# A change to a kernel

A Trainium2 kernel in raw Bass. Each change is traced through the code before it is run; then its result is given, and at the end why.

## The inputs

From the reference program:

~~~python
D_MODEL = 1024
BATCH = 1
SEQ = 512
DEPTH = 2
DEC_BATCH = 8
DEC_SEQ = 1
PAST_LEN = 4096
PAGE_SIZE = 128
N_EVEN = (DEPTH + 1) // 2
N_ODD = DEPTH // 2
CHUNK = 64
CONV_W = 4
EPS = 1e-6
DN_HEADS = 4
DN_DK = 128
DN_DV = 128
DN_QK = DN_HEADS * DN_DK
DN_V = DN_HEADS * DN_DV
DN_CONV_DIM = 2 * DN_QK + DN_V
SSM_HEADS = 8
SSM_P = 64
SSM_INNER = SSM_HEADS * SSM_P
SSM_GROUPS = 2
SSM_N = 128
SSM_CONV_DIM = SSM_INNER + 2 * SSM_GROUPS * SSM_N
MIX_EVEN = DN_V + SSM_INNER
IN_EVEN = DN_CONV_DIM + 2 * DN_HEADS + DN_V + SSM_INNER + SSM_CONV_DIM + SSM_HEADS
GLA_HEADS = 4
GLA_DK = 128
GLA_DV = 256
GLA_K = GLA_HEADS * GLA_DK
GLA_V = GLA_HEADS * GLA_DV
GLA_LR = 16
GLA_NORMALIZER = 16.0
IN_ODD = 2 * GLA_K + 2 * GLA_V + GLA_LR
PEER_HEADS = 8
PEER_DQ = 256
PEER_NKEYS = 128
PEER_TOPK = 16
PEER_N = PEER_NKEYS * PEER_NKEYS
PEER_BLOCK = 256
kernel_name = "hybrid_gdn_ssd_gla_peer_step"
~~~

The reference program's inputs, by name, type and shape:

~~~text
x_prompt: float32 [1, 512, 1024]
x_sample: float32 [8, 1, 1024]
state_dn_conv: float32 [1, 8, 3, 1536]
state_dn: float32 [1, 8, 4, 128, 128]
state_ssm_conv: float32 [1, 8, 3, 1024]
state_ssm: float32 [1, 8, 8, 64, 128]
state_gla: float32 [1, 8, 4, 128, 256]
ln_mix: float32 [2, 1024]
ln_ffn: float32 [2, 1024]
ln_final: float32 [1024]
w_in_even: float32 [1, 1024, 3600]
w_out_even: float32 [1, 1024, 1024]
dn_conv_w: float32 [1, 4, 1536]
dn_a_log: float32 [1, 4]
dn_dt_bias: float32 [1, 4]
dn_norm_w: float32 [1, 128]
ssm_conv_w: float32 [1, 4, 1024]
ssm_conv_b: float32 [1, 1024]
ssm_a_log: float32 [1, 8]
ssm_dt_bias: float32 [1, 8]
ssm_d: float32 [1, 8]
ssm_norm_w: float32 [1, 512]
w_in_odd: float32 [1, 1024, 3088]
gla_w_gate2: float32 [1, 16, 512]
gla_b_gate: float32 [1, 512]
gla_norm_w: float32 [1, 256]
w_out_odd: float32 [1, 1024, 1024]
peer_w_q: float32 [2, 1024, 2048]
peer_keys1: float32 [2, 8, 128, 128]
peer_keys2: float32 [2, 8, 128, 128]
peer_u: float32 [2, 16384, 1024]
peer_v: float32 [2, 16384, 1024]
~~~

## The kernel

This version passes the check below. Parts that the changes do not touch are left out, as marked.

~~~python
import concourse.bass as bass
from concourse import mybir
from contextlib import ExitStack
P = 128
D = 1024
KD = D // P
NP_TOK = 512
NS_TOK = 8
T = 520
EPS = 1e-6
NKEY = 128
TOPK = 16
PH = 8
NEXP = NKEY * NKEY
NPICK = PH * TOPK
RING = 7
SMALL = 8
DIAGS = 4
WSLOTS = 3
STEPS = 138
LEVELS = 7
GC = 32
BIG = 1e30
IDENT, ONES, CAUSAL, STRICT, LEVEL0 = 0, 1, 2, 3, 4
GLAMASK = LEVEL0 + LEVELS
NMASK = GLAMASK + 1
NLOADS = 12
GEMMS = [("even_in", 28), ("even_out", 8), ("query0", 16), ("odd_in", 24), ("odd_out", 8), ("query1", 16)]
BLOCKS = dict(GEMMS)
BASE = {name: sum(b for _, b in GEMMS[:k]) for k, (name, _) in enumerate(GEMMS)}
NBLOCKS = sum(BLOCKS.values())
S = 4
PAIR_AT = (0, 256)
PAIR_N = (256, 264)
MAXN = 264
TILE_AT = (0, 128, 256, 384, 512)
ROWS = (P, P, P, P, NS_TOK)
ORDER = [(name, p) for names in (("even_in", "even_out", "query0"), ("odd_in", "odd_out", "query1"))
         for p in range(2) for name in names]
FIRST_BLOCK = {k: sum(BLOCKS[n] for n, _ in ORDER[:i]) for i, k in enumerate(ORDER)}
UNITS = [(L, t) for L in range(2) for t in (0, 1, S, 2, 3)]
COUNT = [NS_TOK if t == S else NPICK for _, t in UNITS]
FIRST = [sum(COUNT[:u]) for u in range(len(UNITS) + 1)]
ASIDE = [t != S and u < 8 and k % 4 == 2 for u, (_, t) in enumerate(UNITS) for k in range(COUNT[u])]
SUMMED = [sum(ASIDE[:g]) for g in range(len(ASIDE) + 1)]
TURNED = [g - n for g, n in enumerate(SUMMED)]
HAS_ASIDE = [any(ASIDE[FIRST[u]:FIRST[u + 1]]) for u in range(len(UNITS))]
HSLOT = (0, 1, 0, 1, 2)
BEFORE = {u: [v for v in range(u) if HSLOT[UNITS[v][1]] == HSLOT[UNITS[u][1]]][-1:] for u in range(len(UNITS))}
END = 1 << 30
EVEN_B, ODD_A, ODD_B = 0, 260, 521
RATE = 6
LEAD = 2
TOPK_AT = [(-1, 1, -1), (0, 5, 127), (209, 6, 255), (221, 6, 263), (264, 5, 391),
           (423, 3, 519), (521, 5, 647), (723, 6, 775), (735, 6, 783), (785, 3, 911)]
def even_slot(p, off):
    return min(EVEN_B + off, FIRST[2] - 1) if p else -1
def odd_slot(p, off):
    return min(ODD_B + off, FIRST[7] - 1) if p else min(ODD_A + off, FIRST[5] - 1)
def topk_slot(u, off):
    at, _, limit = TOPK_AT[u]
    return -1 if u == 0 else min(at + off, limit)
def step_off(u, i):
    return 5 + i // TOPK_AT[u][1]
def done_off(j):
    return (KD * j + KD - 1) // RATE
E_NORM, E_IN, E_GATE, E_L2, E_SCAN, E_SCAN_LEN = 0, 8, 46, 52, 56, 37
E_SAMPLE, E_MIX, E_OUT, E_QUERY = 130, 162, 169, 186
O_NORM, O_IN, O_GK, O_SCAN, O_SCAN_LEN = 0, 13, 46, 54, 18
O_SAMPLE = 90
O_MIX, O_OUT, O_QUERY = (91, 130), (99, 138), (116, 155)
class Strand:
    def __init__(self, work):
        self.work = work
        self.slot = next(work, END)
    def upto(self, now):
        while self.slot <= now:
            self.slot = next(self.work, END)
def build_program(nc, io):
    f32, u32 = mybir.dt.float32, mybir.dt.uint32
    ALU = mybir.AluOpType
    ACT = mybir.ActivationFunctionType
    X = mybir.AxisListType.X
    with ExitStack() as ctx:
        def sb(name, shape, dt=f32):
            return ctx.enter_context(nc.sbuf_tensor(name, shape, dt))
        sems = {}
        def sem(name):
            if name not in sems:
                sems[name] = ctx.enter_context(nc.semaphore(name))
            return sems[name]
        xT = sb("xT", [P, KD, T])
        wring = sb("wring", [P, WSLOTS, KD, P])
        masks = sb("masks", [P, NMASK, P])
        ln = sb("ln", [P, 5, KD])
        iota = sb("iota", [P, TOPK])
        oneh = sb("oneh", [P, NS_TOK * NS_TOK])
        eps = sb("eps", [P, 4])
        conv_w = sb("conv_w", [P, 20, 4])
        conv_b = sb("conv_b", [P, 20])
        small_w = sb("small_w", [P, KD, 16])
        glr_w = sb("glr_w", [P, KD, 16])
        small_b = sb("small_b", [P, 16])
        a_log = sb("a_log", [P, 12])
        head_w = sb("head_w", [P, 16])
        gate2 = sb("gate2", [17, 512])
        pack = sb("pack", [P, 144])
        ps = ctx.enter_context(nc.psum_tensor("ps", [P, 8, 512], f32))
        ident = masks[:, IDENT, :]
        ones = masks[:, ONES, :]
        causal = masks[:, CAUSAL, :]
        def mask4(k):
            return masks[:, k:k + 1, :].to_broadcast([P, 4, P])
        def bank4(bank):
            return ps[:, bank, :].rearrange("p (h i) -> p h i", h=4)
        ring = sb("ring", [P, RING, 2 * D])
        htok = sb("htok", [P, 3, D])
        otok = sb("otok", [P, D])
        diag = sb("diag", [P, DIAGS, P])
        picked = sb("picked", [P, 2, NPICK], u32)
        gates = sb("gates", [P, 2, NPICK])
        ids = sb("ids", [P, 2, NPICK])
        tail_gate = sb("tail_gate", [P, NS_TOK])
        tail_pick = sb("tail_pick", [P, NS_TOK], u32)
        pre = sb("pre", [P, SMALL])
        act_v = sb("act_v", [P, SMALL])
        gated = sb("gated", [P, SMALL])
        hT = sb("hT", [P, KD, MAXN])
        state = sb("state", [P, 1024])
        s_dn = state[:, 0:512].rearrange("p (h c) -> p h c", h=4)
        s_ssm = state[:, 512:1024]
        s_gla = state[:, :].rearrange("p (h c) -> p h c", h=4)
        KEEP = 8912
        keep = sb("keep", [P, KEEP])
        SCRATCH = 11400
        scratch = sb("scratch", [P, SCRATCH])
        class Region:
            def __init__(self, of, size, at=0):
                self.of, self.at, self.end = of, at, size
            def take(self, *shape, dt=f32):
                n = 1
                for x in shape:
                    n *= x
                v = self.of[:, self.at:self.at + n]
                self.at += n
                assert self.at <= self.end, (self.at, self.end)
                if dt != f32:
                    v = v.bitcast(dt)
                if len(shape) == 2:
                    v = v.rearrange("p (a b) -> p a b", a=shape[0])
                if len(shape) == 3:
                    v = v.rearrange("p (a b c) -> p a b c", a=shape[0], b=shape[1])
                return v
        ev = Region(keep, KEEP)
        conv = ev.take(20, MAXN)
        gz = ev.take(8, MAXN)
        hist = ev.take(20, 3)
        tail_c = ev.take(3, 20)
        g_raw = ev.take(5, 16)
        g_abs = ev.take(5, 16)
        g_sp = ev.take(5, 16)
        g12 = ev.take(5, 12)
        beta = ev.take(5, 4)
        neg_a = ev.take(12)
        norm_at = ev.at
        stage = ev.take(2, MAXN + 3)
        x_new = ev.take(20, NS_TOK)
        sc = Region(scratch, SCRATCH)
        dec = sc.take(12, P)
        erow = sc.take(12, P)
        (nmat, qkt, kbt, kout, vb, pmat, xmat, vt, qi, xd, xo) = [sc.take(4, P) for _ in range(11)]
        kb, wt, vn = vt, vt, xmat
        nl = sc.take(4, 512)
        btk = sc.take(2, P)
        eend = sc.take(12)
        gct = sc.take(12)
        egc = sc.take(12)
        b_e = sc.take(4)
        xd8, xo8 = [v.rearrange("p b (a c) -> p (b a) c", a=2) for v in (xd, xo)]
        cv = Region(scratch, SCRATCH)
        buf_c = cv.take(3, 20, NS_TOK)
        new_c = cv.take(3, 20, NS_TOK)
        acc_c = cv.take(20, NS_TOK)
        tmp_c = cv.take(20, NS_TOK)
        sq8 = Region(scratch, SCRATCH, 9000).take(8, MAXN)
        sm = Region(scratch, 9000)
        sm_dn = sm.take(32, P)
        sm_ssm = sm.take(NS_TOK, 512)
        sm_r = sm.take(4, NS_TOK)
        sm_xd = sm.take(4, NS_TOK)
        sm_val = sm.take(24)
        sm_diag = sm.take(NS_TOK, 24)
        sm_bc = sm.take(NS_TOK, 24)
        od = Region(keep, KEEP)
        oproj = od.take(24, MAXN)
        glrT = od.take(MAXN)
        gk = od.take(2, 512)
        assert od.at <= norm_at
        nm = Region(keep, KEEP, norm_at)
        nsq = nm.take(2, MAXN)
        nacc = nm.take(MAXN)
        nrt = nm.take(MAXN)
        ok = Region(scratch, SCRATCH)
        (bt, dm, dl, e_q, e_k, e_b, kc, ko, gatt, qt, kt, qb) = [ok.take(4, P) for _ in range(12)]
        vtok = ok.take(8, P)
        gk2 = ok.take(2, 512)
        sm_a = ok.take(4, NS_TOK)
        sm_a2 = ok.take(4, NS_TOK)
        sm_q = ok.take(4, NS_TOK)
        og = Region(scratch, SCRATCH)
        sm_gla = [og.take(8, 256) for _ in range(2)]
        o_sq = og.take(8, MAXN)
        o_r = og.take(4, MAXN)
        assert og.at <= ok.at - 96
        tk = Region(scratch, SCRATCH)
        query = tk.take(2 * PH, MAXN)
        keys = tk.take(2 * PH, NKEY)
        score = tk.take(2 * PH, NKEY)
        eq = score.rearrange("p a b -> p (a b)").rearrange("p (h c) -> p h c", h=PH)
        cand_at = tk.at
        cand = tk.take(PH, TOPK * TOPK)
        late = Region(scratch, tk.at, cand_at)
        posu = late.take(PH, TOPK, dt=u32)
        posf = late.take(PH, TOPK)
        diff = late.take(PH, TOPK)
        ssum = late.take(PH)
        topv = tk.take(2 * PH, TOPK)
        topi = tk.take(2 * PH, TOPK, dt=u32)
        topf = tk.take(2 * PH, TOPK)
        bests = tk.take(PH, TOPK)
        bestj = tk.take(PH, TOPK, dt=u32)
        zq = Region(scratch, tk.at, cand_at).take(2 * PH, P)
        zq_own = scratch[:, cand_at:cand_at + 2 * PH * (P + NS_TOK)]\
            .rearrange("p (k c) -> p k c", c=P + NS_TOK)[:, :, 0:NS_TOK]
        sk = Region(scratch, cand_at, cand_at - 2 * PH * NKEY)
        s_score = sk.take(NKEY)
        s_top = sk.take(2 * TOPK)
        s_topi = sk.take(TOPK, dt=u32)
        s_side = sk.take(2, 2, TOPK)
        s_cand = sk.take(TOPK, TOPK)
        s_eq = sk.take(TOPK, TOPK)
        s_best = sk.take(TOPK)
        s_bestj = sk.take(TOPK, dt=u32)
        s_diff = sk.take(TOPK)
# ... lines 245 to 254 left out
        FINAL = ((0, 256, 7, 792), (256, 128, 9, 916), (384, 136, 10, END - 1))
        def norm_no(k, p):
            return 8 + p if k == 4 else 4 * (k // 2) + 2 * p + k % 2
        def norm_cols(k, p):
            return FINAL[p][0:2] if k == 4 else (PAIR_AT[p], PAIR_N[p])
        def norm_slot(k, p):
            if k == 4:
                return lambda off: FINAL[p][3] + off if p < 2 else END - 1
            if k < 2:
                base = E_NORM if k == 0 else E_OUT
                return lambda off: even_slot(p, base + off)
            base = O_NORM if k == 2 else O_OUT[p]
            return lambda off: odd_slot(p, base + off)
        def square_off(k, c):
            return c if k % 2 == 0 else done_off(c) + 1
        def even_scan(n):
            return lambda off: even_slot(n // 2, E_SCAN + E_SCAN_LEN * (n % 2) + off)
        def odd_scan(n):
            return lambda off: odd_slot(n // 2, O_SCAN + O_SCAN_LEN * (n % 2) + off)
# ... lines 274 to 294 left out
        def _(pool):
            LAG = RING
            def even(p):
                def at(off):
                    return even_slot(p, off + LAG)
# ... lines 300 to 336 left out
                def at(off):
                    return odd_slot(p, off + LAG)
# ... lines 339 to 360 left out
            def mixers():
                for layer in (even, odd):
                    for p in range(2):
                        yield from layer(p)
                for p in range(3):
                    yield norm_slot(4, p)(20 + LAG)
                    pool.wait_ge(sem("h_ready"), norm_no(4, p) + 1)
                    c0, n = norm_cols(4, p)
                    pool.dma_start(io["o_y"][:, :, c0:c0 + n], y_out[p]).then_inc(sem("y_stored"), 16)
# ... lines 370 to 372 left out
            front.upto(-1)
            for u, (L, t) in enumerate(UNITS):
                if t == S:
                    pool.wait_ge(sem("tail_chosen"), L + 1)
                else:
                    pool.wait_ge(sem("chosen"), u + 1)
                for k in range(COUNT[u]):
                    g = FIRST[u] + k
                    index = tail_pick[:, k:k + 1] if t == S else picked[:, HSLOT[t], k:k + 1]
                    if g >= RING and ASIDE[g - RING]:
                        pool.wait_ge(sem("side_done"), SUMMED[g - RING + 1])
                    elif g >= RING:
                        pool.wait_ge(sem("v_done"), TURNED[g - RING + 1])
# ... lines 386 to 397 left out
        def _(pe):
            def mm(out, lhsT, rhs, start=True, stop=True):
                return pe.matmul(out, lhsT, rhs, start=start, stop=stop)
            def norm(k, p):
                n = norm_cols(k, p)[1]
                yield norm_slot(k, p)(square_off(k, KD - 1) + 1)
                pe.wait_ge(sem("squares_added"), (norm_no(k, p) + 1) * KD)
                mm(ps[:, 2, 0:n], ones, nacc[:, 0:n]).then_inc(sem("ssq_ready"), 1)
# ... lines 406 to 424 left out
                def col(b):
                    return conv[:, b, at:at + P]
# ... lines 427 to 524 left out
            ROW_BANK = (2, 3, 6, 7)
            def sample_even():
                def slot(off):
                    return even_slot(1, E_SAMPLE + off)
# ... lines 529 to 661 left out
                def slot(off):
                    return odd_slot(1, O_SAMPLE + off)
# ... lines 664 to 722 left out
            def mixers():
                pe.wait_ge(sem("params"), 16 * NLOADS)
                for layer in (even, odd):
                    for p in range(2):
                        yield from layer(p)
                for p in range(3):
                    yield from norm(4, p)
            def choice():
                for u, (L, t) in enumerate(UNITS):
                    rows, p = ROWS[t], t >= 2
                    at = TILE_AT[t] - PAIR_AT[p]
# ... lines 734 to 739 left out
                    if t == 3:
                        pe.wait_ge(sem("dotted"), FIRST[u - 1])
                    if t == 2:
                        pe.wait_ge(sem("tail_chosen"), L + 1)
# ... lines 744 to 769 left out
            def spread(L, b):
                if b >= 2:
                    pe.wait_ge(sem("dotted"), FIRST[5 * L + 2] + b - 1)
                for h in range(2):
                    last = mm(ps[:, 4 + 2 * (b % 2) + h, :], ident[0:NS_TOK, b:b + 1].to_broadcast([NS_TOK, P]),
                              htok[0:NS_TOK, 2, 512 * h:512 * h + 512])
                last.then_inc(sem("spread"), 1)
            front, choose = Strand(mixers()), Strand(choice())
            front.upto(-1)
            choose.upto(-1)
            for u, (L, t) in enumerate(UNITS):
                if t == S:
                    pe.wait_ge(sem("tail_chosen"), L + 1)
                    pe.wait_ge(sem("htok_ready"), u + 2)
                    spread(L, 0)
                    spread(L, 1)
                front.upto(FIRST[u] + LEAD - 1)
                choose.upto(FIRST[u] + LEAD - 1)
                if u:
                    pe.wait_ge(sem("added"), u)
                for k in range(COUNT[u]):
                    g = FIRST[u] + k
                    if not ASIDE[g]:
                        pe.wait_ge(sem("weighed"), TURNED[g + 1])
                        d = TURNED[g] % DIAGS
                        for h in range(2):
                            if t == S:
                                out, weight = ps[0:NS_TOK, h, :], diag[:, d, 0:NS_TOK]
                            else:
                                out, weight = ps[:, h, :], diag[:, d, :]
                            last = mm(out, weight, ring[:, g % RING, D + 512 * h:D + 512 * h + 512], k == 0, k == COUNT[u] - 1)
                        last.then_inc(sem("v_done"), 1)
                    if t == S and k + 2 < NS_TOK:
                        spread(L, k + 2)
                    if k < COUNT[u] - 1:
                        front.upto(min(g + LEAD, FIRST[u + 1] - 1))
                        choose.upto(min(g + LEAD, FIRST[u + 1] - 1))
                pe.wait_ge(sem("otok_ready"), u + 1)
                rows = ROWS[t]
# ... lines 809 to 814 left out
        def _(act):
            def f(out, in_, func, **k):
                return act.activation(out, in_, func, **k)
            def square(k, p, c):
                c0, n = norm_cols(k, p)
                q = norm_no(k, p)
                if k == 4:
                    act.wait_ge(sem("added"), FINAL[p][2])
                elif k % 2:
                    act.wait_ge(sem("gemm_free"), FIRST_BLOCK[("even_out", "odd_out")[k // 2], p] + c + 1)
                elif k:
                    act.wait_ge(sem("added"), (2, 5)[p])
                if q * KD + c > 1:
                    act.wait_ge(sem("squares_added"), q * KD + c - 1)
                f(nsq[:, c % 2, 0:n], xT[:, c, c0:c0 + n], ACT.Square).then_inc(sem("squares_ready"), 1)
            def root(k, p):
                n = norm_cols(k, p)[1]
                act.wait_ge(sem("ssq_ready"), norm_no(k, p) + 1)
                f(nrt[:, 0:n], ps[:, 2, 0:n], ACT.Sqrt, scale=1.0 / D, bias=eps[:, 0:1]).then_inc(sem("root_ready"), 1)
            def norm(k, p):
                slot = norm_slot(k, p)
                for c in range(KD):
                    yield slot(square_off(k, c))
                    square(k, p, c)
                yield slot(square_off(k, KD - 1) + 2)
                root(k, p)
            def copy(name, p, j, dst):
                b = FIRST_BLOCK[name, p] + j
                act.wait_ge(sem("gemm_done"), b + 1)
                f(dst, ps[:, 2 + b % 2, 0:PAIR_N[p]], ACT.Copy).then_inc(sem("gemm_free"), 1)
            def query_copies(L, p, slot, off):
                for j in range(2 * PH):
                    yield slot(p, off + done_off(j) + 1)
                    if p and j == 0:
                        for name, count in ((("even_stored", 64),), (("gla_chunk_stored0", 32), ("gla_chunk_stored1", 32)))[L]:
                            act.wait_ge(sem(name), count)
                    copy(f"query{L}", p, j, query[:, j, 0:PAIR_N[p]])
            def roots(count, out, in_, scale, e):
                act.wait_ge(sem("sums_ready"), count)
                f(out, in_, ACT.Sqrt, scale=scale, bias=eps[:, e:e + 1]).then_inc(sem("roots_ready"), 1)
# ... lines 855 to 871 left out
            def even(p):
                n = PAIR_N[p]
                yield from norm(0, p)
                for j in range(28):
# ... lines 876 to 880 left out
                    else:
                        copy("even_in", p, j, gz[:, j - 20, 0:n])
                    if j % 4 == 1 and 4 < j < 24:
                        i = j // 4 - 1
                        act.wait_ge(sem("conv_done"), 20 * p + 4 * i + 4)
# ... lines 886 to 932 left out
            def scan_odd(n):
                slot = odd_scan(n)
                yield slot(1)
                act.wait_ge(sem("dm_ready"), n + 1)
                f(e_q, dm, ACT.Exp)
                f(e_k, dm, ACT.Exp, scale=-1.0)
                f(e_b, bt, ACT.Exp)
                f(dl, dl, ACT.Exp).then_inc(sem("exps_ready"), 1)
                yield slot(3)
                act.wait_ge(sem("v_mm"), n + 1)
                f(vtok, ps[:, 3:5, :].rearrange("p b (v i) -> p (b v) i", v=4), ACT.Copy).then_inc(sem("vtok_ready"), 1)
# ... lines 944 to 981 left out
            def mixers():
                act.wait_ge(sem("params"), 16 * NLOADS)
                act.wait_ge(sem("eps_ready"), 1)
                for layer in (even, odd):
                    for p in range(2):
                        yield from layer(p)
                for p in range(3):
                    yield from norm(4, p)
            def choice():
                for u, (L, t) in enumerate(UNITS):
                    rows = ROWS[t]
                    if t == S:
# ... lines 994 to 1006 left out
                    for v in BEFORE[u]:
                        act.wait_ge(sem("dotted"), FIRST[v + 1])
                    f(htok[0:rows, HSLOT[t], :].rearrange("p (b i) -> p b i", b=2), ps[0:rows, 4:6, :], ACT.Copy)\
                        .then_inc(sem("htok_ready"), 1)
# ... lines 1011 to 1016 left out
            choose.upto(-1)
            for u, (L, t) in enumerate(UNITS):
                for k in range(COUNT[u]):
                    g = FIRST[u] + k
                    s = g % SMALL
                    act.wait_ge(sem("dotted"), g + 1)
# ... lines 1023 to 1025 left out
                    f(gated[:, s:s + 1], act_v[:, s:s + 1], ACT.Copy, scale=gate).then_inc(sem("gated"), 1)
                    if not ASIDE[g]:
                        act.wait_ge(sem("gated"), g + 1)
                        d = TURNED[g]
# ... lines 1030 to 1037 left out
                    choose.upto(g)
                if HAS_ASIDE[u]:
                    continue
                act.wait_ge(sem("v_done"), TURNED[FIRST[u + 1]])
                if u:
                    act.wait_ge(sem("out_mm"), u)
# ... lines 1044 to 1047 left out
        def _(dve):
            tt, stt, tsc, cp = dve.tensor_tensor, dve.scalar_tensor_tensor, dve.tensor_scalar, dve.tensor_copy
            SUB, ADD, MUL = ALU.subtract, ALU.add, ALU.mult
            scale = float(P) ** -0.5
            def signal(name):
                dve.drain()
                dve.sem_inc(sem(name), 1)
            def bc(v, n):
                return v.rearrange("p (k a) -> p k a", a=1).to_broadcast([P, v.shape[1], n])
            def at_end(v):
                return v[:, :, P - 1:P]
            def add_square(k, p, c):
                n = norm_cols(k, p)[1]
                dve.drain()
                dve.wait_ge(sem("squares_ready"), norm_no(k, p) * KD + c + 1)
                if c == 0:
                    cp(nacc[:, 0:n], nsq[:, 0, 0:n]).then_inc(sem("squares_added"), 1)
                else:
                    tt(nacc[:, 0:n], nacc[:, 0:n], nsq[:, c % 2, 0:n], ADD).then_inc(sem("squares_added"), 1)
            def scale_rows(k, p):
# ... lines 1068 to 1071 left out
                dve.wait_ge(sem("root_ready"), norm_no(k, p) + 1)
                if k == 0 and p or k == 2:
                    dve.wait_ge(sem("htok_mm"), (2, None, 5, 7)[k + p - (k == 0)] if k else 2)
                dve.reciprocal(nrt[:, 0:n], nrt[:, 0:n])
# ... lines 1076 to 1082 left out
            def norm(k, p):
                slot = norm_slot(k, p)
                for c in range(KD):
                    yield slot(square_off(k, c) + 1)
                    add_square(k, p, c)
                yield from scale_rows(k, p)
# ... lines 1089 to 1119 left out
                def wcol(k):
                    return conv_w[:, :, k:k + 1].to_broadcast([P, 20, NS_TOK])
# ... lines 1122 to 1132 left out
            def l2_scale(p, r):
                n = PAIR_N[p]
                for b in range(0, 4, 2):
                    yield even_slot(p, E_L2 + 2 + 2 * r + b // 2)
                    if b == 0:
                        dve.wait_ge(sem("roots_ready"), 4 * p + r + 1)
                    v = sq8[:, 4 * r + b:4 * r + b + 2, 0:n]
                    dve.reciprocal(v, v)
                    dve.drain()
                    x = conv[:, 4 * r + b:4 * r + b + 2, 0:n]
                    tt(x, x, v, MUL)
                signal("l2_done")
# ... lines 1145 to 1158 left out
            def gates_even_end(p):
                count = 2 + p
                r = slice(2 * p, 2 * p + count)
                dve.wait_ge(sem("gates_act"), p + 1)
                tt(g_sp[:, r], g_sp[:, r], g_abs[:, r], ADD)
                if p == 0:
                    tsc(neg_a, neg_a, -1.0, None, MUL)
                dve.drain()
                tt(g12[:, r], g_sp[:, r, 0:12], neg_a.rearrange("p (a c) -> p a c", a=1).to_broadcast([P, count, 12]), MUL)
                signal("g_ready")
# ... lines 1169 to 1171 left out
                def cols(a, b):
                    return conv[:, a:b, at:at + P]
# ... lines 1174 to 1249 left out
            ROW_BANK = (2, 3, 6, 7)
            def sample_even():
                def slot(off):
                    return even_slot(1, E_SAMPLE + off)
                S_ = slice(256, 264)
# ... lines 1255 to 1392 left out
            def chunks(v):
                return v.rearrange("p h (c i) -> p (h c) i", i=GC)
# ... lines 1395 to 1432 left out
                def slot(off):
                    return odd_slot(1, O_SAMPLE + off)
# ... lines 1435 to 1446 left out
                    dve.drain()
                    for b in range(2):
                        yield slot(5 + 9 * q + b)
                        dve.wait_ge(sem("gla_rows"), q + 1)
                        for h in range(4):
                            s = sm_gla[q % 2][:, b * 4 + h, :]
                            o = 256 + 2 * q + b
                            stt(s, ps[:, 2 + 2 * b + h // 2, (h % 2) * 256:(h % 2) * 256 + 256], oproj[:, 4 + h, o:o + 1], s, MUL, ADD)
                    signal("gla_states_new")
                yield slot(11 + 27)
                dve.wait_ge(sem("gla_o_mm"), 4)
                cp(hT[:, :, 256:264], ps[:, 6, 0:64].rearrange("p (k b) -> p k b", k=8))
            def mix_odd(p):
                n = PAIR_N[p]
                signal("mixed")
                for b in range(0, 4, 2):
                    yield odd_slot(p, O_MIX[p] + 3 + b // 2)
                    dve.wait_ge(sem("roots_ready"), 9 + p)
                    dve.reciprocal(o_r[:, b:b + 2, 0:n], o_r[:, b:b + 2, 0:n])
                    dve.drain()
                    for k in range(2 * b, 2 * b + 4):
                        stt(hT[:, k, 0:n], hT[:, k, 0:n], head_w[:, 9 + k % 2:10 + k % 2], o_r[:, k // 2, 0:n], MUL, MUL)
                yield odd_slot(p, O_MIX[p] + 5)
                dve.wait_ge(sem("gz_ready"), 3 + p)
                dve.drain()
                tt(hT[:, :, 0:n], hT[:, :, 0:n], oproj[:, 16:24, 0:n], MUL)
                signal("mix_ready")
            def odd(p):
                yield from norm(2, p)
                dve.memset(glrT[0:17, :], 1.0)
                signal("glr_ones")
                yield from gates_odd(p)
                for i in range(2):
                    yield from scan_odd(2 * p + i)
                if p:
                    yield from sample_odd()
                yield from mix_odd(p)
                yield from residual("odd_out", p, 3)
            def mixers():
                for c, v in enumerate((EPS, P * EPS, 1.0)):
                    dve.memset(eps[:, c:c + 1], v)
                dve.memset(g_raw, 0.0)
                dve.memset(oneh[:, :], 0.0)
                dve.drain()
                dve.memset(oneh[:, 0:NS_TOK * NS_TOK:NS_TOK + 1], 1.0)
                signal("eps_ready")
                dve.wait_ge(sem("params"), 16 * NLOADS)
                for layer in (even, odd):
                    for p in range(2):
                        yield from layer(p)
                for p in range(3):
                    yield from norm(4, p)
            def topk_step(u, i):
                L, t = UNITS[u]
                rows = ROWS[t]
                R = slice(0, rows)
                if i == 0:
                    dve.wait_ge(sem("score_ready"), u + 1)
                if i < 80:
                    part, k = divmod(i, 16)
                    src, vals, idx = score[R, k, :], topv[R, k, :], topi[R, k, :]
                elif 82 <= i < 122:
                    part, k = divmod(i - 82, 8)
                    src, vals, idx = cand[R, k, :], bests[R, k, :], bestj[R, k, :]
                else:
                    part, k = None, 0
                if k == 0:
                    dve.drain()
                if part == 0:
                    dve.max(vals[:, 0:8], src)
                elif part == 1:
                    dve.max_index(idx[:, 0:8], vals[:, 0:8], src)
                elif part == 2:
                    dve.match_replace(out=src, in_to_replace=vals[:, 0:8], in_values=src, imm_value=-3e38)
                elif part == 3:
                    dve.max(vals[:, 8:16], src)
                elif part == 4:
                    dve.max_index(idx[:, 8:16], vals[:, 8:16], src)
                elif i == 80:
                    cp(topf[R], topi[R])
                elif i == 81:
                    v = topv[R].rearrange("p (h s) a -> p h s a", s=2)
                    tt(cand[R].rearrange("p h (a b) -> p h a b", a=TOPK),
                       v[:, :, 0, :].rearrange("p h (a b) -> p h a b", b=1).to_broadcast([rows, PH, TOPK, TOPK]),
                       v[:, :, 1:2, :].to_broadcast([rows, PH, TOPK, TOPK]), ADD)
                elif i == 122:
                    tt(diff[R], bests[R], bests[R, :, 0:1].to_broadcast([rows, PH, TOPK]), SUB)\
                        .then_inc(sem("best_diff"), 1)
                elif i < 133:
                    side, j = divmod(i - 123, 5)
                    op, by = ((ALU.logical_shift_right, 4), (ALU.bitwise_and, 15))[side]
                    e4 = eq[R].rearrange("p h (k a) -> p h k a", a=TOPK)
                    if j == 0:
                        tsc(posu[R], bestj[R], by, None, op)
                    elif j == 1:
                        cp(posf[R], posu[R])
                    elif j == 2:
                        tt(eq[R].rearrange("p h (k a) -> p (h k) a", a=TOPK),
                           posf[R].rearrange("p h (k a) -> p (h k) a", a=1).to_broadcast([rows, NPICK, TOPK]),
                           iota[R].rearrange("p (k a) -> p k a", k=1).to_broadcast([rows, NPICK, TOPK]), ALU.is_equal)
                    elif j == 3:
                        of = topf[R].rearrange("p (h s) a -> p h s a", s=2)[:, :, side:side + 1, :]
                        tt(e4, e4, of.to_broadcast([rows, PH, TOPK, TOPK]), MUL)
                    else:
                        dve.reduce_sum(ids[R, side, :], eq[R].rearrange("p h (k a) -> p (h k) a", a=TOPK), axis=X)
                elif i == 133:
                    stt(picked[R, HSLOT[t], :], ids[R, 0, :], float(NKEY), ids[R, 1, :], MUL, ADD)
                elif i == 134:
                    dve.wait_ge(sem("best_exp"), u + 1)
                    dve.reduce_sum(ssum[R], diff[R], axis=X)
                elif i == 135:
                    dve.reciprocal(ssum[R], ssum[R])
                elif i == 136:
                    for v in BEFORE[u]:
                        dve.wait_ge(sem("gated"), FIRST[v + 1])
                    tt(gates[R, HSLOT[t], :].rearrange("p (h k) -> p h k", h=PH), diff[R],
                       ssum[R].rearrange("p (h a) -> p h a", a=1).to_broadcast([rows, PH, TOPK]), MUL)
                elif i == 137:
                    dve.sem_inc(sem("chosen"), 1)
            def best16(vals, idx, src):
                dve.max(vals[:, 0:8], src)
                dve.drain()
                dve.max_index(idx[:, 0:8], vals[:, 0:8], src)
                dve.drain()
                dve.match_replace(out=src, in_to_replace=vals[:, 0:8], in_values=src, imm_value=-3e38)
                dve.drain()
                dve.max(vals[:, 8:16], src)
                dve.drain()
                dve.max_index(idx[:, 8:16], vals[:, 8:16], src)
                dve.drain()
            def sample_choice(u, L):
                yield topk_slot(u, 0)
                dve.memset(zq, 0.0).then_inc(sem("zeroed"), 1)
                yield topk_slot(u, 5)
                dve.wait_ge(sem("score_ready"), u + 1)
                best16(s_top[:, 0:TOPK], s_topi, s_score)
                cp(s_top[:, TOPK:2 * TOPK], s_topi).then_inc(sem("halves_ready"), 1)
                yield topk_slot(u, 8)
                dve.wait_ge(sem("halves_mm"), L + 1)
                cp(s_side[R64], ps[R64, 6, 0:4 * TOPK].rearrange("p (s f a) -> p s f a", s=2, f=2))
                dve.drain()
                tt(s_cand[R64], s_side[R64, 0, 0, :].rearrange("p (a b) -> p a b", b=1).to_broadcast([64, TOPK, TOPK]),
                   s_side[R64, 1, 0:1, :].to_broadcast([64, TOPK, TOPK]), ADD)
                dve.drain()
                yield topk_slot(u, 9)
                best16(s_best[R64], s_bestj[R64], s_cand[R64].rearrange("p a b -> p (a b)"))
                tt(s_diff[R64], s_best[R64], s_best[R64, 0:1].to_broadcast([64, TOPK]), SUB).then_inc(sem("best_diff"), 1)
                yield topk_slot(u, 10)
                for side, (op, by) in enumerate(((ALU.logical_shift_right, 4), (ALU.bitwise_and, 15))):
                    tsc(s_posu[R64], s_bestj[R64], by, None, op)
                    dve.drain()
                    cp(s_posf[R64], s_posu[R64])
                    dve.drain()
                    tt(s_eq[R64], s_posf[R64].rearrange("p (k a) -> p k a", a=1).to_broadcast([64, TOPK, TOPK]),
                       iota[R64].rearrange("p (k a) -> p k a", k=1).to_broadcast([64, TOPK, TOPK]), ALU.is_equal)
                    dve.drain()
                    tt(s_eq[R64], s_eq[R64], s_side[R64, side, 1:2, :].to_broadcast([64, TOPK, TOPK]), MUL)
                    dve.drain()
                    dve.reduce_sum(s_id[R64, side, :], s_eq[R64], axis=X)
                dve.drain()
                stt(s_id[R64, 0, :], s_id[R64, 0, :], float(NKEY), s_id[R64, 1, :], MUL, ADD)
                yield topk_slot(u, 11)
                dve.wait_ge(sem("best_exp"), u + 1)
                dve.reduce_sum(s_sum[R64], s_diff[R64], axis=X)
                dve.drain()
                dve.reciprocal(s_sum[R64], s_sum[R64])
                dve.drain()
                tsc(s_id[R64, 1, :], s_diff[R64], s_sum[R64, 0:1], None, MUL)
                dve.drain()
                for side in range(2):
                    tt(ids[R64, side, :].rearrange("p (h k) -> p h k", h=PH),
                       s_id[R64, side:side + 1, :].to_broadcast([64, PH, TOPK]),
                       own_head.rearrange("p (h a) -> p h a", a=1).to_broadcast([64, PH, TOPK]), MUL)
                signal("chosen")
                yield topk_slot(u, 12)
                dve.wait_ge(sem("tail_mm"), L + 1)
                for v in BEFORE[u]:
                    dve.wait_ge(sem("gated"), FIRST[v + 1])
                cp(tail_pick[:, :], ps[:, 7, 0:NS_TOK])
                cp(tail_gate[:, :], ps[:, 7, NS_TOK:2 * NS_TOK])
                signal("tail_chosen")
            def choice():
                for u, (L, t) in enumerate(UNITS):
                    if u == 0:
                        dve.wait_ge(sem("iota_ready"), 1)
                    if t == S:
                        yield from sample_choice(u, L)
                        continue
                    for i in range(STEPS):
                        yield topk_slot(u, step_off(u, i))
                        topk_step(u, i)
            def add_v(g):
                u = [v for v in range(len(UNITS)) if FIRST[v] <= g][-1]
                weight = gated[:, g % SMALL:g % SMALL + 1]
                dve.wait_ge(sem("gated"), g + 1)
                if SUMMED[g] == SUMMED[FIRST[u]]:
                    if u:
                        dve.wait_ge(sem("out_mm"), u)
                    last = tsc(otok[:, :], ring[:, g % RING, D:2 * D], weight, None, MUL)
                else:
                    last = stt(otok[:, :], ring[:, g % RING, D:2 * D], weight, otok[:, :], MUL, ADD)
                last.then_inc(sem("side_done"), 1)
            def join_out(u):
                dve.wait_ge(sem("v_done"), TURNED[FIRST[u + 1]])
                dve.wait_ge(sem("side_done"), SUMMED[FIRST[u + 1]])
                x = otok.rearrange("p (b i) -> p b i", b=2)
                tt(x, x, ps[:, 0:2, :], ADD).then_inc(sem("otok_ready"), 1)
            def add_out(u):
                dve.wait_ge(sem("out_mm"), u + 1)
                t = UNITS[u][1]
                x = xT[:, :, TILE_AT[t]:TILE_AT[t] + ROWS[t]]
                if t == S:
                    y = ps[:, 0, 0:KD * NS_TOK].rearrange("p (c b) -> p c b", c=KD)
                else:
                    y = ps[:, 0:2, :].rearrange("p b (c i) -> p (b c) i", c=4)
                tt(x, x, y, ADD).then_inc(sem("added"), 1)
            front, choose = Strand(mixers()), Strand(choice())
            front.upto(-1)
            choose.upto(-1)
            for u, (L, t) in enumerate(UNITS):
                if t != S:
                    dve.wait_ge(sem("htok_ready"), u + 1)
                if t == S:
                    add_v(FIRST[u] - 2)
                    join_out(u - 1)
                for k in range(COUNT[u]):
                    g = FIRST[u] + k
                    if t == S:
                        dve.wait_ge(sem("spread"), L * NS_TOK + k + 1)
                        h = ps[:, 4 + 2 * (k % 2):6 + 2 * (k % 2), :]
                    else:
                        h = htok[:, HSLOT[t], :]
                    dve.wait_ge(sem(f"uv_loaded{g % RING}"), 16 * (g // RING + 1))
                    x = ring[:, g % RING, 0:D]
                    if t == S:
                        x = x.rearrange("p (b i) -> p b i", b=2)
                    stt(x, x, 1.0, h, MUL, MUL, accum_out=pre[:, g % SMALL:g % SMALL + 1]).then_inc(sem("dotted"), 1)
                    if g >= 2 and ASIDE[g - 2] and not (t == S and k == 0):
                        add_v(g - 2)
                    if k == 0 and u and t != S and HAS_ASIDE[u - 1]:
                        join_out(u - 1)
                    if k == 1 and u:
                        add_out(u - 1)
                    front.upto(g)
                    choose.upto(g)
            add_out(len(UNITS) - 1)
            front.upto(END - 1)
INPUTS = dict(
    masks=(P, NMASK, P), xT=(P, KD, T), ln=(P, 5, KD), conv_w=(P, 20, 4), conv_b=(P, 20), small_w=(P, KD, 16),
    glr_w=(P, KD, 16), head_w=(P, 16), gate2=(17, 512), small_b=(1, 16), a_log=(1, 12),
    pack=(P, 144),
    conv_buf=(P, 3, 20, NS_TOK), s_dn=(P, 32 * P), s_ssm=(P, NS_TOK * 512), s_gla=(P, 32 * 256),
    keys0=(P, 16, NKEY), keys1=(P, 16, NKEY), weights=(NBLOCKS, P, D),
    uv0=(NEXP, 2 * D), uv1=(NEXP, 2 * D))
OUTPUTS = dict(
    o_y=(P, KD, T), o_conv_p=(P, 3, 20), o_conv_s=(P, 3, 20, NS_TOK), o_dn=(P, 9, 512), o_ssm=(P, 9, 512),
    o_gla=(P, 9, 1024))
def constant_masks():
    import numpy as np
    r, c = np.arange(P)[:, None], np.arange(P)[None, :]
    m = [r == c, r == r + 0 * c, c >= r, c > r]
    for l in range(LEVELS):
        s = 1 << l
        m.append((r // (2 * s) == c // (2 * s)) & (r // s < c // s))
    m.append((r // GC == c // GC) & (c >= r))
    return np.ascontiguousarray(np.stack(m, axis=1).astype(np.float32))
def packing():
    import numpy as np
    r = np.arange(P)[:, None]
    c = np.arange(64)[None, :]
    sides = [(r // 8 == 2 * (c // 8) + side) & (r % 8 == c % 8) for side in range(2)]
    j = np.arange(8)[None, :]
    return np.ascontiguousarray(np.concatenate(sides + [r // 8 == j, r % 8 == j], axis=1).astype(np.float32))
def kernel(**inp):
    import numpy as np
    import concourse.bacc as bacc
    from concourse.bass_utils import run_bass_kernel_spmd
    A = {k: np.asarray(v) for k, v in inp.items()}
    f = np.ascontiguousarray
    def rows(w):
        return w.reshape(KD, P, -1).transpose(1, 0, 2)
    def blocks(w):
        return w.reshape(KD, P, -1, P).transpose(2, 1, 0, 3).reshape(-1, P, D)
    def cols(v):
        return v.reshape(-1, P).T
    we, wo = A["w_in_even"][0], A["w_in_odd"][0]
    qkv, a_in, b_in, gate, z, xbc, dt_in = np.split(we, [1536, 1540, 1544, 2056, 2568, 3592], axis=1)
    qk, v_in, glr, og = np.split(wo, [1024, 2048, 2064], axis=1)
    x = np.concatenate([A["x_prompt"][0], A["x_sample"][:, 0]], axis=0)
    zero = np.zeros
    keys = [np.stack([A["peer_keys1"][l], A["peer_keys2"][l]], axis=1).reshape(16, NKEY, P).transpose(2, 0, 1)
            for l in range(2)]
    conv_buf = np.concatenate([A["state_dn_conv"][0], A["state_ssm_conv"][0]], axis=2)
    ins = dict(
        masks=constant_masks(),
        pack=packing(),
        xT=x.T.reshape(KD, P, T).transpose(1, 0, 2),
        ln=np.stack([A["ln_mix"][0], A["ln_ffn"][0], A["ln_mix"][1], A["ln_ffn"][1], A["ln_final"]])
        .reshape(5, KD, P).transpose(2, 0, 1),
        conv_w=np.concatenate([A["dn_conv_w"][0], A["ssm_conv_w"][0]], axis=1).reshape(4, 20, P).transpose(2, 1, 0),
        conv_b=np.concatenate([zero((12, P), np.float32), A["ssm_conv_b"][0].reshape(8, P)], axis=0).T,
        small_w=rows(np.concatenate([a_in, dt_in, b_in], axis=1)),
        glr_w=rows(glr),
        head_w=np.concatenate([cols(A["dn_norm_w"][0]), cols(A["ssm_norm_w"][0]),
                               cols(np.repeat(A["ssm_d"][0], 64)), cols(A["gla_norm_w"][0]),
                               cols(A["gla_b_gate"][0]), zero((P, 1), np.float32)], axis=1),
        gate2=np.concatenate([A["gla_w_gate2"][0], A["gla_b_gate"]], axis=0),
        small_b=np.concatenate([A["dn_dt_bias"][0], A["ssm_dt_bias"][0], zero(4, np.float32)])[None],
        a_log=np.concatenate([A["dn_a_log"][0], A["ssm_a_log"][0]])[None],
        conv_buf=conv_buf.reshape(NS_TOK, 3, 20, P).transpose(3, 1, 2, 0),
        s_dn=A["state_dn"][0].transpose(2, 0, 1, 3).reshape(P, -1),
        s_ssm=A["state_ssm"][0].transpose(3, 0, 1, 2).reshape(P, -1),
        s_gla=A["state_gla"][0].transpose(2, 0, 1, 3).reshape(P, -1),
        keys0=keys[0], keys1=keys[1],
        weights=np.concatenate([blocks(np.concatenate([qkv, xbc, gate, z], axis=1)), blocks(A["w_out_even"][0]),
                                blocks(A["peer_w_q"][0]), blocks(np.concatenate([qk, v_in, og], axis=1)),
                                blocks(A["w_out_odd"][0]), blocks(A["peer_w_q"][1])], axis=0),
    )
    for l in range(2):
        ins[f"uv{l}"] = np.concatenate([A["peer_u"][l], A["peer_v"][l]], axis=1)
    ins = {k: f(v) for k, v in ins.items()}
    nc = bacc.Bacc("TRN2", target_bir_lowering=False, num_devices=1)
    f32 = mybir.dt.float32
    io = {k: nc.dram_tensor("in_" + k, s, f32, kind="ExternalInput").ap() for k, s in INPUTS.items()}
    for k, s in INPUTS.items():
        assert ins[k].shape == s and ins[k].dtype == np.float32, (k, ins[k].shape, s)
    io.update({k: nc.dram_tensor("out_" + k, s, f32, kind="ExternalOutput").ap() for k, s in OUTPUTS.items()})
    for k in ("keys", "uv"):
        io[k] = [io[f"{k}0"], io[f"{k}1"]]
    build_program(nc, io)
    r = run_bass_kernel_spmd(nc, [{"in_" + k: v for k, v in ins.items()}], core_ids=[0]).results[0]
    y = r["out_o_y"].transpose(2, 1, 0).reshape(T, D)
    tail = r["out_o_conv_p"].transpose(1, 2, 0).reshape(1, 1, 3, 2560)
    new = r["out_o_conv_s"].transpose(3, 1, 2, 0).reshape(1, NS_TOK, 3, 2560)
    dn = r["out_o_dn"].reshape(P, 9, 4, P).transpose(1, 2, 0, 3)[None]
    ssm = r["out_o_ssm"].reshape(P, 9, 8, 64).transpose(1, 2, 3, 0)[None]
    gla = r["out_o_gla"].reshape(P, 9, 4, 256).transpose(1, 2, 0, 3)[None]
    return (f(y[None, :NP_TOK]), f(y[NP_TOK:, None]), f(tail[..., :1536]), f(dn[:, :1]), f(tail[..., 1536:]),
            f(ssm[:, :1]), f(gla[:, :1]), f(new[..., :1536]), f(dn[:, 1:]), f(new[..., 1536:]), f(ssm[:, 1:]),
            f(gla[:, 1:]))
~~~

## The check

Each version is built for the chip and then run in the instruction-level simulator with its race detector on. The run must end, and the outputs must be finite and agree with the reference within bounds. A version can fail by a data race, a semaphore race, a deadlock, NaN or inf, wrong values, a read of memory that it has not written, or a refusal by the build. The simulator fills memory that was never written with NaN and refuses most reads of bytes that still belong to an earlier tile.

## Change 1, to the kernel above

~~~diff
--- before.py
+++ after.py
@@ -41,7 +41,10 @@
 UNITS = [(L, t) for L in range(2) for t in (0, 1, S, 2, 3)]
 COUNT = [NS_TOK if t == S else NPICK for _, t in UNITS]
 FIRST = [sum(COUNT[:u]) for u in range(len(UNITS) + 1)]
-ASIDE = [t != S and u < 8 and k % 4 == 2 for u, (_, t) in enumerate(UNITS) for k in range(COUNT[u])]
+SHARE = {0: "00211111", 1: "11123100", 3: "01311133", 4: "30000000", 5: "01321111", 6: "12320000"}
+WHICH = ((), (2,), (1, 3), (1, 2, 3), (0, 1, 2, 3))
+ASIDE = [u in SHARE and 0 < k < COUNT[u] - 1 and k % 4 in WHICH[int(SHARE[u][k // 16])]
+         for u in range(len(UNITS)) for k in range(COUNT[u])]
 SUMMED = [sum(ASIDE[:g]) for g in range(len(ASIDE) + 1)]
 TURNED = [g - n for g, n in enumerate(SUMMED)]
 HAS_ASIDE = [any(ASIDE[FIRST[u]:FIRST[u + 1]]) for u in range(len(UNITS))]
@@ -1667,8 +1670,10 @@
                 if t != S:
                     dve.wait_ge(sem("htok_ready"), u + 1)
                 if t == S:
-                    add_v(FIRST[u] - 2)
-                    join_out(u - 1)
+                    if ASIDE[FIRST[u] - 2]:
+                        add_v(FIRST[u] - 2)
+                    if HAS_ASIDE[u - 1]:
+                        join_out(u - 1)
                 for k in range(COUNT[u]):
                     g = FIRST[u] + k
                     if t == S:
~~~

### Trace

1. Hunk 1 replaces `ASIDE`. It was `k % 4 == 2` in units 0, 1, 3, 4, 5, 6. Now a digit of `SHARE` per 16 picks selects residues from `WHICH`, with `0 < k < COUNT[u] - 1`. `SUMMED`, `TURNED` and `HAS_ASIDE` follow; touched are otok, ring, gated, diag, banks 0-1, and the semaphores side_done, v_done and weighed. Hunk 2 guards `add_v(FIRST[u] - 2)` and `join_out(u - 1)` before an S unit.

2. Indices. FIRST = 0, 128, 256, 264, 392, 520, 648, 776, 784, 912, 1040. Each string has 8 digits and k // 16 reaches 7. The digits used are 0 to 3. `HAS_ASIDE` stays true for units 0, 1, 3, 4, 5, 6, so otok keeps the same producer per unit.

3. Does the PE accumulation group still open and close? `mm(..., k == 0, k == COUNT[u] - 1)` sits under `if not ASIDE[g]`. The new bounds exclude k = 0 and k = 127, so both ends always run on the PE. Closed by `0 < k < COUNT[u] - 1`.

4. Is any aside pick skipped or added twice? Picks run at slot g through `ASIDE[g - 2]`. Before S unit 2, g = 254 is unit 1's k = 126, whose digit is 0; the guard skips it. Before unit 7, k = 126 of unit 6 also has digit 0. At k = 1 of the next unit, g - 2 is the excluded k = 127. At unit 1, k = 0, pick 126 (residue 2, digit 1 gives only residue 2) is added before `join_out(0)`. Every pick is added once.

5. Can counts deadlock? The pool reloads slot g % 7 after side_done reaches `SUMMED[g - 6]`, or v_done reaches `TURNED[g - 6]`. The DVE adds pick g - 7 at slot g - 5, before it needs load g. ACT's gated ring is 8 deep: writing gated for g + 8 needs dot g + 8, issued after `add_v(g)`. No cycle appears in these lines. The lines of ACT that write diag are left out; TURNED keeps counting only PE picks.

6. Does the first aside pick meet an otok still being read? With pick k = 1, `add_v` comes at k = 3 and waits `out_mm` for u; `add_out(u - 1)` at k = 1 already waited for it. Closed.

7. What orders one accumulation into otok before the next? `stt(otok[:, :], ring[...], weight, otok[:, :], MUL, ADD)` reads and writes all of otok on the DVE. The only wait in front is `dve.wait_ge(sem("gated"), g + 1)`. Old spacing was four: `add_v(g)` follows dot g + 2, while `add_v(g + 4)` waits for gated g + 5, which needs dot g + 4, issued after `add_v(g)`. That round trip through ACT covered the earlier write.

8. New spacing, middle trip: unit 1 has digit 3 for k = 64..79, slots 192..207. Picks 193, 194, 195 are aside. DVE order is dot 195, `add_v(193)`, dot 196, `add_v(194)`. The second waits gated 195, which needs only dot 194, issued before `add_v(193)`. Nothing in that wait covers the write to otok. Spacing two fails likewise: `add_v(g + 2)` needs dot g + 2, issued just before `add_v(g)`.

9. Does the wait of dot 196 on uv_loaded help? Its load waited on pick 189's release, older than 193. It does not cover it.

10. Does strand work put a drain between? The choice for unit 1 ends at slot 32, and unit 2's starts at 209. The norm after even_out has its last add_square near 169 + 12 = 181, with scale_rows soon after; the queries from 186 are copied by ACT; odd pass 0 starts at 260. Parts of those bodies are left out, but the printed slots leave the DVE strand empty around 193..207. No drain is seen there.

11. Is program order enough? The Trainium skill's VectorE page says the per-instruction DRAIN does not make a same-engine read-after-write safe and that a semaphore is treated as needed; it measured one intervening op as removing the stale read, which is an observation about silicon, not an ordering edge. This code itself treats it as needed: `add_square` drains before accumulating into nacc although dots intervene, and `join_out` waits on the DVE's own side_done.

12. Weighing: indices, groups, counts and joins hold. The remaining fault is the unordered write and read of otok between close `add_v` calls, present on every schedule in digit-2 and digit-3 stretches without a strand drain. The forecast is a data race report on otok; the doubt is whether the detector credits DVE queue order.

Verdict before the run: it fails with a data race (chance of passing: 27 in 100).

### Result

The version failed with a data race.

~~~text
RaceCondition: Single-core race (core 0)
READ(otok) without proper synchronization with prior op WRITE(otok) which is DVE instruction #738, but this READ is only synchronized with DVE instructions through #737.
Prior Instruction I-20128 : DVE TensorScalarPtr wait:S[gated]>=36 out=[dt.float32@otok_set:[[1024, 128], [1, 1024]]] in=[dt.float32@ring_set+1024:[[14336, 128], [1, 1024]], dt.float32@gated_set+3:[[8, 128], [1, 1]], dt.float32@otok_set:[[1024, 128], [1, 1024]]] op0=AluOpType.mult reverse0=False op1=AluOpType.add reverse1=False apply_transpose=False is_tensor_scalar_addr=False is_scalar_tensor_tensor=True is_tensor_tensor_scan=False negate_second_output=False  update:S[side_done]++1
Current Instruction I-20134 : DVE TensorScalarPtr wait:S[gated]>=38 out=[dt.float32@otok_set:[[1024, 128], [1, 1024]]] in=[dt.float32@ring_set+5120:[[14336, 128], [1, 1024]], dt.float32@gated_set+5:[[8, 128], [1, 1]], dt.float32@otok_set:[[1024, 128], [1, 1024]]] op0=AluOpType.mult reverse0=False op1=AluOpType.add reverse1=False apply_transpose=False is_tensor_scalar_addr=False is_scalar_tensor_tensor=True is_tensor_tensor_scan=False negate_second_output=False  update:S[side_done]++1
~~~

## Trying a fix

Steps 7 and 8 found this fault. `gated>=36` and `gated>=38` mark picks 35 and 37 of unit 0, the spacing-two case: #738 writes otok, and the accumulating read is ordered only through #737. The repair must wait for the preceding `side_done` before `stt` reads otok.

~~~diff
--- before.py
+++ after.py
@@ -1648,4 +1648,5 @@
                     last = tsc(otok[:, :], ring[:, g % RING, D:2 * D], weight, None, MUL)
                 else:
+                    dve.wait_ge(sem("side_done"), SUMMED[g])
                     last = stt(otok[:, :], ring[:, g % RING, D:2 * D], weight, otok[:, :], MUL, ADD)
                 last.then_inc(sem("side_done"), 1)
~~~

`SUMMED[g]` counts exactly the aside additions before pick g, all issued earlier on the DVE, so the wait can be met and covers the last otok write. The increment of pick g follows the wait. The first addition of a unit keeps its `out_mm` wait, and `join_out` waits for the last one. The remaining risk is a second fault in the left-out ACT diag lines or the denser schedule. Chance of passing: 88 in 100.

The patched version passed the check.

The run confirms that the added `side_done` wait closes the race; the patched version was not run on a chip. This cures the fault and keeps all of change 1. The words "The repair must wait for the preceding `side_done`" are too strict: a `dve.drain()` in front of the `stt`, as `add_square` has in front of its add, would also order the two adds; that was not tried. One more clause is too wide: "The first addition of a unit keeps its `out_mm` wait" fails for unit 0, where `if u:` skips that wait.

## Why change 1 failed

The rule comes from the message, and from the code's own `dve.drain()` at the head of `add_square`: order on the DVE queue does not by itself order a write and a later read of otok. In the passing kernel the same `stt` stood four picks apart, and the `gated` wait covered the earlier add.

The Trainium skill's VectorE page says the DRAIN does not make a same-engine read-after-write safe, but measured that one intervening DVE op removes the stale read. At least one dot stands between these adds, so on that measurement only the checker objects; this kernel was not run on a chip.

The trace in hindsight. Steps 7 and 8 decided it: step 7 states the rule, and step 8's sentence on a spacing of two is the printed pair.

The pair worked by hand, 193 and 194, lies in unit 1; the reported pair comes earlier, in unit 0. Step 10 rested on partly left-out bodies. Why picks 33 and 35 were not reported first, though the same arithmetic applies, is likely a strand drain in lines left out.

The result settles step 12's doubt: the detector does not credit DVE queue order by itself, with no covering wait or drain between the two adds. Steps 3 to 6, on groups, counts and joins, agree with the pass of the patched version, which differs from the failing one only by the added wait.

To carry over. When a change packs read-modify-write instructions on one VectorE buffer closer together, recompute for the new smallest spacing which earlier instruction each existing wait really covers. A cross-engine round trip that ordered them at spacing four may stop short at spacing two.
